# Encoder block: three sequence mixers, gated merge, top-k expert feed-forward

A Trainium2 kernel in raw Bass, and a series of changes to it. Each change is traced through the code, then its result is given.

Weights stream through four `raw` buffers as half-chunks: the sync queue loads them, ScalarE rounds them to `whi`, GpSimd makes `wlo`, and TensorE multiplies both parts into PSUM banks. Phases run in program order: input norms, memory attention, the `DIL_S` dilated-attention loop, the `HG` recurrent loop, the gated merge, the output projection, top-k selection and the expert sub-blocks. ScalarE evacuates banks, applies table functions and issues most stores, while VectorE does sums, maxima, reciprocals and low parts. A `Steps` object gives one engine in one phase a counting semaphore: every named step adds 1, and `wait` asks for that step's number in a given iteration. Other semaphores count DMAs by 16 and buffer hand-overs by 1.

## The inputs

The reference program's inputs, by name, type and shape:

~~~text
x: float32 [1, 512, 2048]
mem: float32 [1, 256, 2048]
g_mix: float32 [1, 2048]
w_in: float32 [1, 2048, 12800]
b_gate: float32 [1, 6144]
lb_fwd_logits: float32 [2, 768]
lb_bwd_logits: float32 [2, 768]
g_hgrn: float32 [1, 128]
w_mem_kv: float32 [1, 2048, 1024]
g_mem: float32 [1, 2048]
w_up: float32 [1, 2048, 2048]
w_out: float32 [1, 2048, 2048]
g_ffn: float32 [1, 2048]
w_peer_q: float32 [1, 2048, 2048]
peer_sub_keys: float32 [1, 2, 128, 128]
peer_u: float32 [1, 16384, 2048]
peer_v: float32 [1, 16384, 2048]
g_final: float32 [2048]
~~~

## The kernel

This version passes the check below. Parts that the changes do not touch are left out, as marked.

~~~python
from contextlib import ExitStack
import concourse.bass as bass
from concourse import mybir
ALU = mybir.AluOpType
ACT = mybir.ActivationFunctionType
F32 = mybir.dt.float32
F32R = mybir.dt.float32r
U32 = mybir.dt.uint32
I32 = mybir.dt.int32
AX_X = mybir.AxisListType.X
P = 128
D = 2048
KT = D // P
T = 512
TT = T // P
MEM = 256
MT = MEM // P
EPS = 1e-6
HG = 6
DIL_G = 3
DIL_S = 2
MH = 4
PH = 8
TOPK = 16
NK = 128
LEVELS = [64, 32, 16, 8, 4, 2, 1]
HT = 8
HW = HT * P
DMW = T + 3 * P
NEG = -3.0e38
N_KV = 2 * MH
N_MQ = MH
N_DIL = 3 * DIL_G
N_DIL_GATES = 3
N_D = N_DIL + N_DIL_GATES
N_HGC = 5
N_HG_GATES = 7
N_H = N_HGC + N_HG_GATES
N_GATE = 3 * KT
C_MQ = N_KV
C_D = C_MQ + N_MQ
C_H = C_D + DIL_S * N_D
C_UP = C_H + HG * N_H
C_OUT = C_UP + KT
C_PQ = C_OUT + KT
C_U = C_PQ + 2 * PH
C_V = C_U + NK
HALVES = 2 * (C_V + NK)
U_1, U_2, U_3, U_B, U_C = 24, 8, 8, 64, 24
TB = 32
NTB = T // TB
assert DIL_S * N_DIL_GATES + HG * N_HG_GATES == N_GATE
C_ID, C_ONE, C_DM = 0, P, 2 * P
C_SCAN = C_DM + 3 * DMW
C_IOTA = C_SCAN + TT * (P + 1)
C_IO16 = C_IOTA + P
C_SL = C_IO16 + TOPK
NCONST = C_SL + 12
P_MIX, P_MEM, P_FFN, P_FIN = 0, KT, 2 * KT, 3 * KT
P_BG = 4 * KT
P_LBF = P_BG + N_GATE
P_LBB = P_LBF + 2 * HG
P_HG = P_LBB + 2 * HG
NPRM = P_HG + 1
class Steps:
    def __init__(self, sem, names, base=0):
        self.sem, self.names, self.n = sem, list(names), len(names)
        self.where = {s: k + 1 for k, s in enumerate(self.names)}
        self.base, self.next = base, 0
        assert len(self.where) == self.n
    def done(self, instruction, name):
        assert self.names[self.next % self.n] == name, (self.names[self.next % self.n], name)
        self.next += 1
        instruction.then_inc(self.sem, 1)
    def at(self, name, it=0):
        return it * self.n + (self.base + self.where[name])
    def wait(self, eng, name, it=0):
        eng.wait_ge(self.sem, self.at(name, it))
    def wait_iterations(self, eng, it):
        eng.wait_ge(self.sem, it * self.n + self.base)
def norm_names():
    act = [f"sq{k}" for k in range(KT)] + ["sqrt"] + [f"hi{k}" for k in range(KT)]
    pe = [f"mm{k}" for k in range(KT)]
    dve = ["ms", "rcp"]
    for k in range(KT):
        dve += [f"xn{k}"] + ([f"lo{k - 1}"] if k else [])
    return act, pe, dve + [f"lo{KT - 1}"]
def mem_names():
    u = [(h, tt) for h in range(MH) for tt in range(TT)]
    pe = [f"vt{h}" for h in range(MH)] + [f"sc{h}{tt}" for h, tt in u[:2]]
    for k, (h, tt) in enumerate(u):
        pe += [f"pt{h}{tt}", f"pv{h}{tt}"] + ([f"sc{u[k + 2][0]}{u[k + 2][1]}"] if k + 2 < len(u) else [])
    dve = [f"vm{h}" for h in range(MH)]
    for h, tt in u:
        dve += [f"{s}{h}{tt}" for s in ("mx", "nm", "rc", "sp", "ev")] + ([f"ov{h}"] if tt == TT - 1 else [])
    return pe, dve, [f"ex{h}{tt}" for h, tt in u]
TRIPLES = [(tt, a) for tt in range(TT) for a in range(2)]
def dil_names():
    pe = [f"vt{g}" for g in range(3)]
    dve = ["slopes"] + [f"vp{g}{a}" for g in range(3) for a in range(2)]
    act = []
    for q in range(len(TRIPLES)):
        pe += [f"{s}{q}{g}" for s in ("sc", "pt", "pv") for g in range(3)]
        for g in range(3):
            dve += [f"sm{q}{g}", f"mx{q}{g}"]
        dve += [f"{s}{q}" for s in ("nm", "mm", "dd", "zs", "z", "rz", "w")]
        dve += [f"sp{q}{g}" for g in range(3)] + [f"ev{q}{g}" for g in range(3)]
        act += [f"ed{q}"] + [f"ex{q}{g}" for g in range(3)]
    return pe, dve + [f"od{g}" for g in range(3)], act
def hg_names():
    dve = ["par", "f0", "f1", "k0", "k1", "ks", "vn", "sc0", "sc1", "t00", "t01", "a0"]
    act = ["ln0", "ln1"]
    for l in range(7):
        if l < 6:
            dve += [f"t{l + 1}0", f"t{l + 1}1"]
        dve += [f"qo{l}", f"qe{l}", f"ke{l}", f"ko{l}"]
        if l:
            dve += [f"wait{l - 1}", f"cp{l - 1}"]
        act += [f"ee{l}", f"eo{l}"]
    dve += ["ts0", "ts1", "wait6", "cp6", "qs0", "ks0", "qs1", "ks1", "et0", "et1",
            "sf1", "sb2", "sf2", "sb1", "sf3", "sb0", "silu", "ms", "rcp", "o1", "o2"]
    act += ["dec", "x10", "x20", "x11", "x21", "sq", "sqrt"]
    pe = ["vt", "p0"] + [f"pl{l}" for l in range(7)] + ["kt0", "kt1", "u0", "u1", "o", "nm"]
    return pe, dve, act
def topk_names():
    dve = ["cp"]
    for w, s in ((0, "ma"), (1, "ia"), (None, "mr"), (2, "mb"), (3, "ib")):
        dve += [f"wait{w}"] * (w is not None) + [f"{s}{x}{p}" for x in range(TT) for p in range(2)]
    dve += ["if", "cand"]
    for w, s in ((4, "Ma"), (5, "Ia"), (None, "Mr"), (6, "Mb"), (7, "Ib")):
        dve += [f"wait{w}"] * (w is not None) + [f"{s}{x}" for x in range(TT)]
    return dve + ["sub", "hi", "lo", "hif", "lof", "eq0", "pr0", "out0", "eq1", "pr1", "out1"]
def encoder_block_kernel(nc, x_t, mem_t, const, level_mask, params, sub_keys_t,
                         w_kv, w_in, w_up, w_out, w_pq, w_u, w_v, out_t):
    ctx = ExitStack()
    with ctx:
        def sb(name, shape, dt=F32):
            return ctx.enter_context(nc.sbuf_tensor(name, shape, dt))
        def sem(name):
            return ctx.enter_context(nc.semaphore(name))
        def dram(name, shape):
            return nc.dram_tensor(name, shape, F32, kind="Internal").ap()
# ... lines 143 to 162 left out
        WA = 15400
        arena = sb("arena", [P, WA])
        ident = cst[:, C_ID:C_ID + P]
        ones = cst[:, C_ONE:C_ONE + P]
        dist = cst[:, C_DM:C_DM + 3 * DMW].rearrange("p (g w) -> p g w", g=3)
        scan_ones = cst[:, C_SCAN:C_SCAN + TT * (P + 1)]
        iota = cst[:, C_IOTA:C_IOTA + P]
        iota16 = cst[:, C_IO16:C_IO16 + TOPK]
        bank = [ctx.enter_context(nc.psum_tensor(f"bank{b}", [P, T], F32)) for b in range(8)]
        acc = bank[0:2]
        w_loaded = [sem(f"w_loaded{s}") for s in range(4)]
        w_hi_made = sem("w_hi_made")
        w_lo_made = sem("w_lo_made")
        half_done = sem("half_done")
        acc_free = sem("acc_free")
# ... lines 178 to 214 left out
        hid_product = sem("hid_product")
        hid_hi = sem("hid_hi")
        hid_lo = sem("hid_lo")
        y_added = sem("y_added")
        result_out = [sem(f"result_out{b}") for b in range(2)]
        na, npe, nd = norm_names()
        scaled_only = [s for s in nd if not s.startswith("lo")]
        norm = [(Steps(sem(f"norm_act{r}"), na), Steps(sem(f"norm_pe{r}"), npe),
                 Steps(sem(f"norm_dve{r}"), nd if r < 3 else scaled_only)) for r in range(4)]
        mp, md, ma = (Steps(sem(f"mem_{e}"), n) for e, n in zip(("pe", "dve", "act"), mem_names()))
        dp, dd, da = (Steps(sem(f"dil_{e}"), n) for e, n in zip(("pe", "dve", "act"), dil_names()))
        hp, hd, ha = (Steps(sem(f"hg_{e}"), n) for e, n in zip(("pe", "dve", "act"), hg_names()))
        UP = ["bg", "m1", "m2", "m3", "a1", "a2"]
        up = Steps(sem("merge_dve"), UP, 2 * len(UP))
        tk = Steps(sem("topk_dve"), topk_names())
        def carve(at, *shape):
            n = 1
            for k in shape:
                n *= k
            assert at + n <= WA, (at, shape)
            v = arena[:, at:at + n]
            names = "abcd"[:len(shape)]
            if len(shape) > 1:
                v = v.rearrange(f"p ({' '.join(names)}) -> p {' '.join(names)}",
                                **{k: s for k, s in zip(names[:-1], shape[:-1])})
            return v
        class Area:
            def __init__(self, at=0):
                self.at = at
            def __call__(self, *shape):
                v = carve(self.at, *shape)
                n = 1
                for k in shape:
                    n *= k
                self.at += n
                return v
# ... lines 251 to 348 left out
        def _(sp):
            def stream(w, first):
                skip = 4 if first == 0 else 0
                for s in range(skip):
                    sp.dma_start(raw[s][:], w[s]).then_inc(w_loaded[s], 16)
                with sp.Fori(skip // 4, w.shape[0] // 4) as i:
                    for s in range(4):
                        sp.wait_ge(w_lo_made, 4 * i + (first + s - 3))
                        sp.dma_start(raw[s][:], w[4 * i + s]).then_inc(w_loaded[s], 16)
            m = 0
            for w in (w_kv, w_in, w_up, w_out, w_pq, w_u, w_v):
                stream(w, m)
                m += w.shape[0]
            assert m == HALVES
        @block.gpsimd
        def _(pool):
            with pool.Fori(0, HALVES // 4) as i:
                for s in range(4):
                    pool.wait_ge(w_hi_made, 4 * i + (s + 1))
                    nc.gpsimd.tensor_tensor(wlo[s][:], raw[s][:], whi[s][:], ALU.subtract).then_inc(w_lo_made, 1)
        @block.scalar
        def _(act):
            A = nc.scalar
            def round_half(q, s, first=False):
                act.wait_ge(w_loaded[s], 16 * q + 16)
                if not first:
                    act.wait_ge(half_done, 4 * q + (s - 3))
                A.activation(whi[s][:], raw[s][:], ACT.Copy).then_inc(w_hi_made, 1)
            def ahead(n, i, per, part):
                m = 2 * n + 4 + part
                round_half(i * (per // 2) + m // 4, m % 4)
            def chunk_ready(n, i, per):
                act.wait_ge(half_done, i * (2 * per) + (2 * n + 2))
# ... lines 382 to 389 left out
            def norm_squares(r, src, width):
                na_, np_, _ = norm[r]
                for k in range(KT):
                    if k >= 2:
                        np_.wait(act, f"mm{k - 2}")
                    na_.done(A.activation(nsq[:, k % 2, 0:width], src[:, k], ACT.Square), f"sq{k}")
            def norm_root(r, width):
                norm[r][2].wait(act, "ms")
                norm[r][0].done(A.activation(nrm[:, 0:width], nrm[:, 0:width], ACT.Sqrt), "sqrt")
            def norm_hi(r, width):
                for k in range(KT):
                    norm[r][2].wait(act, f"xn{k}")
                    norm[r][0].done(A.activation(xhi[:, k, 0:width], ntmp[:, k % 2, 0:width], ACT.Copy), f"hi{k}")
# ... lines 403 to 436 left out
            md.wait(act, f"ov{MH - 1}")
            act.dma_start(mix_dram[2 * HG + MH - 1], om[:, (MH - 1) % 2]).then_inc(mem_out[(MH - 1) % 2], 16)
            def gate_chunk_out(n, i, per, b, waited, tile):
                act.wait_ge(gate_out[b], waited)
                A.activation(gst[:, b], acc[n % 2][:], ACT.Copy).then_inc(acc_free, 1)
            def gate_store(n, i, per, b, tile):
                act.wait_ge(acc_free, i * per + (n + 3))
                act.dma_start(gate_dram[tile], gst[:, b]).then_inc(gate_out[b], 16)
            with act.Fori(0, DIL_S) as i:
                for c in range(N_DIL):
# ... lines 447 to 451 left out
                    A.activation(qkv[:, c // 3, c % 3], acc[n % 2][:], ACT.Copy,
                                 scale=0.125 if c < 3 else 1.0).then_inc(acc_free, 1)
                    ahead(n, i, N_D, 1)
                for q in range(len(TRIPLES)):
# ... lines 456 to 468 left out
                dd.wait(act, "od2", i)
                act.dma_start(dil_tiles[i], od).then_inc(dil_out, 16)
            act.wait_ge(dil_out, 16 * DIL_S)
            act.wait_ge(mem_out[0], 32)
            act.wait_ge(mem_out[1], 32)
            act.wait_ge(pads_zero, 4)
            with act.Fori(0, HG) as i:
                for c in range(N_HGC):
# ... lines 477 to 480 left out
                    if c == 0:
                        hd.wait_iterations(act, i)
                        A.activation(hq, a_[:], ACT.Copy).then_inc(acc_free, 1)
                    elif c == 1:
                        A.activation(hv, a_[:], ACT.Copy).then_inc(acc_free, 1)
                    elif c < 4:
                        A.activation(hf[:, c - 2], a_[:], ACT.Sigmoid).then_inc(acc_free, 1)
# ... lines 488 to 495 left out
                for x in range(2 * N_HG_GATES):
# ... lines 497 to 513 left out
                    if x == 8:
                        hd.wait(act, "ts1", i)
                        ha.done(A.activation(hdec, hb[:, :, :, P], ACT.Exp), "dec")
                        for d in range(2):
                            if d:
                                hd.wait(act, "ks0", i)
                            ha.done(A.activation(he[:, 0].rearrange("p (a b) -> p a b", a=TT),
                                                 hb[:, d, :, 1 - d:P + 1 - d], ACT.Exp), f"x1{d}")
# ... lines 522 to 530 left out
                hd.wait(act, "o2", i)
                act.dma_start(mix_dram[i], hres).then_inc(hg_out, 16)
            act.dma_start(skt, sub_keys_t).then_inc(sub_keys_in, 16)
            act.wait_ge(hg_out, 16 * HG)
            act.wait_ge(gate_out[0], 16 * (2 * DIL_S + 4 * HG))
            act.wait_ge(gate_out[1], 16 * (DIL_S + 3 * HG))
            hd.wait_iterations(act, HG)
            act.dma_start(gt[:, 0], gate_cols[0]).then_inc(gate_in[0], 16)
            for k in range(4):
                act.dma_start(ob[:, k], mix_dram[k]).then_inc(mix_in[k], 16)
            act.wait_ge(half_done, 2 * C_UP)
            for k in range(KT):
                act.wait_ge(mix_in[k % 4], 16 * (k // 4 + 1))
                A.activation(xhi[:, k], ob[:, k % 4], ACT.Copy).then_inc(mix_hi, 1)
                if 1 <= k <= KT - 4:
                    act.wait_ge(mix_lo, k)
                    act.dma_start(ob[:, (k - 1) % 4], mix_dram[k + 3]).then_inc(mix_in[(k - 1) % 4], 16)
            def merge_tile(u, i, last):
                if not last:
                    up.wait_iterations(act, 2 * i + u)
                    act.dma_start(gt[:, 1 - u], gate_cols[2 * i + (u + 1)]).then_inc(gate_in[1 - u], 16)
                ahead(C_UP + u, i, 2, 0)
                act.wait_ge(gate_in[u], 16 * i + 16)
                up.wait(act, "bg", 2 * i + u)
                for b in range(3):
                    A.activation(gt[:, u, b], gt[:, u, b], ACT.Sigmoid, bias=bgc[:, u, b:b + 1]).then_inc(gates_made, 1)
                ahead(C_UP + u, i, 2, 1)
            E2 = KT // 2 - 1
            with act.Fori(0, E2) as i:
                for u in range(2):
                    merge_tile(u, i, False)
            merge_tile(0, E2, False)
            merge_tile(1, E2, True)
            up.wait_iterations(act, KT)
            act.wait_ge(mix_lo, KT)
            act.dma_start(xres[:, 0], x_t[:, 0]).then_inc(xres_in[0], 16)
            act.wait_ge(half_done, 2 * C_OUT)
            for k in range(KT):
                A.activation(xhi[:, k], merged[:, k], ACT.Copy).then_inc(merged_hi, 1)
            def out_tile(u, i, last):
                if not last:
                    act.wait_ge(out_read, 2 * i + u)
                    act.dma_start(xres[:, 1 - u], x_t[:, 2 * i + (u + 1)]).then_inc(xres_in[1 - u], 16)
                ahead(C_OUT + u, i, 2, 0)
                ahead(C_OUT + u, i, 2, 1)
            with act.Fori(0, E2) as i:
                for u in range(2):
                    out_tile(u, i, False)
            out_tile(0, E2, False)
            out_tile(1, E2, True)
            act.wait_ge(out_read, KT)
            act.dma_start(res_dram.rearrange("k p t -> p k t"), y).then_inc(residual_out, 16)
            norm_squares(2, y, T)
            norm_root(2, T)
            norm_hi(2, T)
            act.wait_ge(residual_out, 16)
            norm[2][2].wait(act, f"lo{KT - 1}")
            act.sem_inc(acc2_free, 2)
            with act.Fori(0, PH) as i:
                for u in range(2):
                    ahead(C_PQ + u, i, 2, 0)
                    chunk_ready(C_PQ + u, i, 2)
                    A.activation(qpt[:, u], acc[u][:], ACT.Copy).then_inc(acc2_free, 1)
                    ahead(C_PQ + u, i, 2, 1)
                for u in range(2):
                    act.wait_ge(score_done, 2 * i + (u + 1))
                    A.activation(scores[:, :, 2 * i + u], bank[2 + u][:].rearrange("p (a b) -> p a b", a=TT), ACT.Copy)\
                        .then_inc(score_saved, 1)
            def expert_chunk(c, i, per):
                n = C_U + c
                u = c % 2
                ahead(n, i, per, 0)
                chunk_ready(n, i, per)
                act.wait_ge(gelu_out[u], i * (8 * per) + 16 * (c // 2))
                A.activation(eg[:, u], acc[n % 2][:], ACT.Gelu).then_inc(acc2_free, 1)
                ahead(n, i, per, 1)
                act.wait_ge(acc2_free, i * per + (2 * PH + c + 3))
                act.dma_start(act_dram[i * per + c], eg[:, u]).then_inc(gelu_out[u], 16)
            def expert_chunks(first, count):
                with act.Fori(0, count // 2) as i:
                    for u in range(2):
                        expert_chunk(first + u, i, 2)
# ... lines 613 to 636 left out
            for b in range(2):
                act.wait_ge(gmat_out[b], 16 * (NTB // 2))
                act.wait_ge(gelu_out[b], 16 * (NK // 2))
            act.dma_start(y, res_dram.rearrange("k p t -> p k t")).then_inc(residual_in, 16)
            def load_gates(s, r):
                act.dma_start(gsb[:, r], gmat_dram[:, :, bass.ds(8 * s + 4 * r, 4), :]
                              .rearrange("b p j t -> p b (j t)")).then_inc(gmat_in[r], 16)
            def load_gelu(s, k):
                act.dma_start(agb[:, k % 2], act_dram[8 * s + k]).then_inc(gelu_in[k % 2], 16)
            def hidden(s, k, half):
                act.wait_ge(hid_product, 8 * s + (k + 1))
                A.activation(xhi[:, 8 * half + k], htmp[:, k % 2], ACT.Copy).then_inc(hid_hi, 1)
            for r in range(2):
                load_gates(0, r)
# ... lines 651 to 684 left out
            for k in range(KT):
                norm[3][2].wait(act, f"xn{k}")
                act.dma_start(out_t[k], ntmp[:, k % 2]).then_inc(result_out[k % 2], 16)
            for b in range(2):
                act.wait_ge(result_out[b], 16 * (KT // 2))
        @block.vector
        def _(dve):
            V = nc.vector
            dve.wait_ge(consts_in, 48)
            lgt = prm[:, P_LBF:P_LBF + 24].rearrange("p (d l h) -> p d l h", d=2, l=2)
            sh = lbs[:, 0:24].rearrange("p (d l h) -> p d l h", d=2, l=2)
            ex = lbs[:, 24:48].rearrange("p (d l h) -> p d l h", d=2, l=2)
            mx = lbs[:, 48:60].rearrange("p (d h) -> p d h", d=2)
            sm = lbs[:, 60:72].rearrange("p (d h) -> p d h", d=2)
            count = [0]
            def pause(steps, after, name, it):
                steps.wait(dve, after, it)
                steps.done(V.memset(small[:, 76:77], 0.0), name)
            def link(ins):
                count[0] += 1
                ins.then_inc(lb_dve, 1)
                dve.wait_ge(lb_dve, count[0])
            link(V.tensor_tensor(mx[:, 0], lgt[:, 0, 0], lgt[:, 0, 1], ALU.max))
            link(V.tensor_tensor(mx[:, 1], lgt[:, 1, 0], lgt[:, 1, 1], ALU.max))
# ... lines 709 to 711 left out
            def norm_rest(r, src, width, gcol, outputs):
                na_, np_, nd_ = norm[r]
                b = bank[7 - r % 2]
                np_.wait(dve, f"mm{KT - 1}")
                nd_.done(V.tensor_scalar(nrm[:, 0:width], b[:, 0:width], 1.0 / D, EPS, ALU.mult, ALU.add), "ms")
                na_.wait(dve, "sqrt")
                nd_.done(V.reciprocal(nrm[:, 0:width], nrm[:, 0:width]), "rcp")
                nd_.wait(dve, "rcp")
                def lo(k):
                    na_.wait(dve, f"hi{k}")
                    nd_.done(V.tensor_tensor(xlo[:, k, 0:width], ntmp[:, k % 2, 0:width],
                                             xhi[:, k, 0:width], ALU.subtract), f"lo{k}")
                for k in range(KT):
                    if not outputs and k >= 2:
                        dve.wait_ge(result_out[k % 2], 16 * (k // 2))
                    if outputs and k >= 2:
                        nd_.wait(dve, f"lo{k - 2}")
                    nd_.done(V.scalar_tensor_tensor(ntmp[:, k % 2, 0:width], src[:, k], prm[:, gcol + k:gcol + k + 1],
                                                    nrm[:, 0:width], ALU.mult, ALU.mult), f"xn{k}")
                    if outputs and k:
                        lo(k - 1)
                if outputs:
                    lo(KT - 1)
            dve.wait_ge(mem_in, 16)
            norm_rest(0, src_mem, MEM, P_MEM, True)
            dve.wait_ge(lb_act, 1)
            for d in range(2):
                link(V.tensor_tensor(sm[:, d], ex[:, d, 0], ex[:, d, 1], ALU.add))
            link(V.reciprocal(sm, sm))
# ... lines 741 to 751 left out
            for h in range(MH):
                for tt in range(TT):
# ... lines 754 to 757 left out
                    md.done(V.tensor_scalar(mxs[:, 2 + u:3 + u], mxs[:, u:u + 1], -float(P) ** -0.5, None, ALU.mult),
                            f"nm{h}{tt}")
                    ma.wait(dve, f"ex{h}{tt}")
                    md.done(V.reciprocal(mxs[:, 6 + u:7 + u], mxs[:, 4 + u:5 + u]), f"rc{h}{tt}")
                    md.wait(dve, f"rc{h}{tt}")
# ... lines 763 to 775 left out
            with dve.Fori(0, DIL_S) as i:
# ... lines 777 to 784 left out
                for q, (tt, a_) in enumerate(TRIPLES):
# ... lines 786 to 808 left out
                    for g in range(3):
                        dp.wait(dve, f"pt{q}{g}", i)
                        dd.done(V.tensor_copy(ptd[:, g], bank[2 + g][:].rearrange("p (a b) -> p a b", a=TT)),
                                f"ev{q}{g}")
                dve.wait_ge(dil_out, 16 * i)
                dp.wait(dve, f"pv{len(TRIPLES) - 1}2", i)
                for g in range(3):
                    dd.done(V.tensor_copy(od[:, g], bank[5 + g][:]), f"od{g}")
            dd.wait_iterations(dve, DIL_S)
            dve.wait_ge(dil_out, 16 * DIL_S)
            dp.wait(dve, f"pv{len(TRIPLES) - 1}2", DIL_S - 1)
            for d in range(2):
                V.memset(hlf[:, d, :, 0:1], 0.0).then_inc(pads_zero, 1)
            V.memset(hst, 0.0).then_inc(pads_zero, 1)
            with dve.Fori(0, HG) as i:
                hd.done(V.tensor_copy(hpar, lbt[:, i]), "par")
# ... lines 825 to 842 left out
                def level_diff(l):
                    L = LEVELS[l]
# ... lines 845 to 851 left out
                                                ALU.subtract), f"t{l}{d}")
                level_diff(0)
                hp.wait(dve, "p0", i)
                hd.done(V.tensor_copy(ham, bank[3][:].rearrange("p (a b) -> p a b", a=TT)), "a0")
                def keep_level(l):
                    hp.wait(dve, f"pl{l}", i)
                    pause(hd, f"cp{l - 1}" if l else "a0", f"wait{l}", i)
                    hd.done(V.copy_predicated(ham, lmask[:, l:l + 1, :].broadcast_to([P, TT, P]),
                                              bank[4 + l % 2][:].rearrange("p (a b) -> p a b", a=TT)), f"cp{l}")
                for l in range(7):
                    L = LEVELS[l]
                    if l < 6:
                        level_diff(l + 1)
# ... lines 865 to 867 left out
                    def half(ap, odd):
                        return ap.rearrange("p (m c) -> p m c", c=2 * L)[:, :, L * odd:L * odd + L]
# ... lines 870 to 904 left out
                hd.done(V.tensor_tensor(hsg, hsg, hgt, ALU.mult), "silu")
                hp.wait(dve, "nm", i)
                hd.done(V.tensor_scalar(hr, bank[3][:], 1.0 / P, EPS, ALU.mult, ALU.add), "ms")
                ha.wait(dve, "sqrt", i)
                hd.done(V.reciprocal(hr, hr), "rcp")
                hd.wait(dve, "rcp", i)
                dve.wait_ge(hg_out, 16 * i)
                hd.done(V.scalar_tensor_tensor(hres, bank[2][:], prm[:, P_HG:P_HG + 1], hr, ALU.mult, ALU.mult), "o1")
                hd.wait(dve, "o1", i)
                hd.done(V.tensor_tensor(hres, hres, hsg, ALU.mult), "o2")
            for k in range(KT):
                dve.wait_ge(mix_hi, k + 1)
                V.tensor_tensor(xlo[:, k], ob[:, k % 4], xhi[:, k], ALU.subtract).then_inc(mix_lo, 1)
            dve.wait_ge(hg_out, 16 * HG)
            dve.sem_inc(up.sem, 2 * len(UP))
            bg_v = prm[:, P_BG:P_BG + N_GATE].rearrange("p (b j) -> p b j", b=3)
            with dve.Fori(0, KT // 2) as i:
                for u in range(2):
                    j = 2 * i + u
                    dve.wait_ge(gates_made, 6 * i + 3 * u)
                    up.done(V.tensor_copy(bgc[:, u], bg_v[:, :, 2 * i + u]), "bg")
                    dve.wait_ge(gates_made, 6 * i + (3 * u + 3))
                    dve.wait_ge(half_done, 4 * i + (2 * C_UP + 2 * u + 2))
                    bk = bank[3 * u:3 * u + 3]
                    up.done(V.tensor_tensor(merged[:, 2 * i + u], gt[:, u, 0], bk[0][:], ALU.mult), "m1")
                    up.done(V.tensor_tensor(umul[:, 0], gt[:, u, 1], bk[1][:], ALU.mult), "m2")
                    up.done(V.tensor_tensor(umul[:, 1], gt[:, u, 2], bk[2][:], ALU.mult), "m3")
                    up.wait(dve, "m2", j)
                    up.done(V.tensor_tensor(merged[:, 2 * i + u], merged[:, 2 * i + u], umul[:, 0], ALU.add), "a1")
                    up.wait(dve, "a1", j)
                    up.done(V.tensor_tensor(merged[:, 2 * i + u], merged[:, 2 * i + u], umul[:, 1], ALU.add), "a2")
            for k in range(KT):
                dve.wait_ge(merged_hi, k + 1)
                V.tensor_tensor(xlo[:, k], merged[:, k], xhi[:, k], ALU.subtract).then_inc(merged_lo, 1)
            with dve.Fori(0, KT // 2) as i:
                for u in range(2):
                    dve.wait_ge(xres_in[u], 16 * i + 16)
                    dve.wait_ge(half_done, 4 * i + (2 * C_OUT + 2 * u + 2))
                    dve.wait_ge(merged_lo, KT)
                    V.tensor_tensor(y[:, 2 * i + u], xres[:, u], acc[u][:], ALU.add).then_inc(out_read, 1)
            dve.wait_ge(out_read, KT)
            norm_rest(2, y, T, P_FFN, True)
            with dve.Fori(0, PH) as i:
                dve.wait_ge(score_saved, 2 * i + 2)
                tk.wait_iterations(dve, i)
                pairs = [(x, p) for x in range(TT) for p in range(2)]
                tk.done(V.tensor_copy(sw, scores[:, :, bass.ds(2 * i, 2), :]), "cp")
                pause(tk, "cp", "wait0", i)
                for x, p in pairs:
                    tk.done(V.max(v16[:, x, p, 0:8], sw[:, x, p]), f"ma{x}{p}")
                pause(tk, "ma31", "wait1", i)
                for x, p in pairs:
                    tk.done(V.max_index(i16[:, x, p, 0:8], v16[:, x, p, 0:8], sw[:, x, p]), f"ia{x}{p}")
                for x, p in pairs:
                    tk.done(V.match_replace(sw2[:, x, p], v16[:, x, p, 0:8], sw[:, x, p], NEG), f"mr{x}{p}")
                pause(tk, "mr31", "wait2", i)
                for x, p in pairs:
                    tk.done(V.max(v16[:, x, p, 8:16], sw2[:, x, p]), f"mb{x}{p}")
                pause(tk, "mb31", "wait3", i)
                for x, p in pairs:
                    tk.done(V.max_index(i16[:, x, p, 8:16], v16[:, x, p, 8:16], sw2[:, x, p]), f"ib{x}{p}")
                tk.wait(dve, "ib31", i)
                tk.done(V.tensor_copy(i16f, i16), "if")
                tk.done(V.tensor_tensor(cand, v16[:, :, 0].unsqueeze(3).broadcast_to([P, TT, TOPK, TOPK]),
                                        v16[:, :, 1].unsqueeze(2).broadcast_to([P, TT, TOPK, TOPK]), ALU.add), "cand")
                pause(tk, "cand", "wait4", i)
                cf = cand.rearrange("p a b c -> p a (b c)")
                cf2 = cand2.rearrange("p a b c -> p a (b c)")
                for x in range(TT):
                    tk.done(V.max(best[:, x, 0:8], cf[:, x]), f"Ma{x}")
                pause(tk, "Ma3", "wait5", i)
                for x in range(TT):
                    tk.done(V.max_index(pos[:, x, 0:8], best[:, x, 0:8], cf[:, x]), f"Ia{x}")
                for x in range(TT):
                    tk.done(V.match_replace(cf2[:, x], best[:, x, 0:8], cf[:, x], NEG), f"Mr{x}")
                pause(tk, "Mr3", "wait6", i)
                for x in range(TT):
                    tk.done(V.max(best[:, x, 8:16], cf2[:, x]), f"Mb{x}")
                pause(tk, "Mb3", "wait7", i)
                for x in range(TT):
                    tk.done(V.max_index(pos[:, x, 8:16], best[:, x, 8:16], cf2[:, x]), f"Ib{x}")
                tk.done(V.tensor_tensor(sel[:, 2, :, bass.ds(TOPK * i, TOPK)], best,
                                        best[:, :, 0:1].broadcast_to([P, TT, TOPK]), ALU.subtract), "sub")
                tk.wait(dve, "Ib3", i)
                tk.done(V.tensor_scalar(phi, pos, 4, None, ALU.logical_shift_right), "hi")
                tk.done(V.tensor_scalar(plo, pos, 15, None, ALU.bitwise_and), "lo")
                tk.wait(dve, "lo", i)
                tk.done(V.tensor_copy(phif, phi), "hif")
                tk.done(V.tensor_copy(plof, plo), "lof")
# ... lines 994 to 1016 left out
            dve.wait_ge(sel_saved, 4)
            V.tensor_tensor(glo[:], gtt, ghi[:], ALU.subtract).then_inc(sel_saved, 1)
            dve.wait_ge(sel_saved, 5)
            with dve.Fori(0, NTB // 2) as i:
                for b in range(2):
# ... lines 1022 to 1025 left out
                    for g in range(8):
                        q = 8 * b + g
                        dve.wait_ge(gmat_done, 16 * i + q - 1) if q >= 1 else dve.wait_ge(gmat_done, 16 * i)
                        for x in range(4):
                            t, slot = 4 * g + x, 4 * (q % 2) + x
# ... lines 1031 to 1037 left out
            def product(s, k):
                dve.wait_ge(gmat_in[k // 4], 16 * s + 16)
                dve.wait_ge(gelu_in[k % 2], 64 * s + 16 * (k // 2 + 1))
                if not (isinstance(s, int) and s == 0 and k < 2):
                    dve.wait_ge(hid_lo, 8 * s + (k - 1))
                g4 = gsb[:, k // 4].rearrange("p b (j t) -> p b j t", j=4)
                V.tensor_tensor(htmp[:, k % 2].rearrange("p (b t) -> p b t", b=NTB),
                                agb[:, k % 2].rearrange("p (b t) -> p b t", b=NTB), g4[:, :, k % 4], ALU.mult)\
                    .then_inc(hid_product, 1)
            def low_part(s, k, half):
                dve.wait_ge(hid_hi, 8 * s + (k + 1))
                V.tensor_tensor(xlo[:, 8 * half + k], htmp[:, k % 2], xhi[:, 8 * half + k], ALU.subtract)\
                    .then_inc(hid_lo, 1)
# ... lines 1051 to 1054 left out
            def sub_block_add(s, par, prepare):
                for x in range(KT):
                    if prepare and x % 2 == 0:
                        product(s + 1, x // 2)
                    dve.wait_ge(half_done, KT * s + (2 * C_V + x + 1))
                    if not (isinstance(s, int) and s == 0):
                        dve.wait_ge(y_added, KT * s + (x + 1 - KT))
                    V.tensor_tensor(y[:, x], y[:, x], acc[x % 2][:], ALU.add).then_inc(y_added, 1)
                    if prepare and x % 2:
                        low_part(s + 1, x // 2, 1 - par)
# ... lines 1065 to 1074 left out
        def _(pe):
            M = nc.tensor
            def half(m, s, out, tiles, k0, first, last, width=T):
                pe.wait_ge(w_lo_made, m + 1)
                for k in tiles:
                    h, l = xhi[:, k0 + k, 0:width], xlo[:, k0 + k, 0:width]
                    f, e = first and k == tiles[0], last and k == tiles[-1]
                    M.matmul(out, whi[s][:, k], h, start=f, stop=False)
                    M.matmul(out, whi[s][:, k], l, start=False, stop=False)
                    ins = M.matmul(out, wlo[s][:, k], h, start=False, stop=e)
                return ins
            def chunk_half(n, i, per, x, width=T, k0=0):
                s = (2 * n + x) % 4
                half(i * (2 * per) + (2 * n + x), s, acc[n % 2][:, 0:width], list(range(8)), 8 * x, x == 0, x == 1,
                     width).then_inc(half_done, 1)
            def take_acc(n, i, per):
                pe.wait_ge(acc_free, i * per + (n + 1))
            def take_acc2(n, i, per):
                pe.wait_ge(acc2_free, i * per + (n - C_PQ + 1))
            def norm_sums(r, width):
                na_, np_, _ = norm[r]
                for k in range(KT):
                    na_.wait(pe, f"sq{k}")
                    np_.done(M.matmul(bank[7 - r % 2][:, 0:width], ones, nsq[:, k % 2, 0:width],
                                      start=(k == 0), stop=(k == KT - 1)), f"mm{k}")
# ... lines 1100 to 1122 left out
            def mem_scores(k):
                h, tt = units[k]
                if k >= 2:
                    ma.wait(pe, f"ex{units[k - 2][0]}{units[k - 2][1]}")
                mp.done(M.matmul(bank[2 + k % 2][:, 0:MEM], qm[:, h, P * tt:P * tt + P], kvm[:, h],
                                 start=True, stop=True), f"sc{h}{tt}")
# ... lines 1129 to 1149 left out
            with pe.Fori(0, DIL_S) as i:
# ... lines 1151 to 1160 left out
                for q, (tt, a_) in enumerate(TRIPLES):
                    for g in range(3):
                        dd.wait(pe, f"ev{q - 1}{g}" if q else f"vp{g}1", i)
                        r = slice(64 * a_, 64 * a_ + 64)
                        dp.done(M.matmul(bank[2 + g][:], qkv[r, 0, g, P * tt:P * tt + P], qkv[r, 1, g],
# ... lines 1166 to 1176 left out
                    for g in range(3):
# ... lines 1178 to 1181 left out
                        dp.done(ins, f"pv{q}{g}")
            dd.wait_iterations(pe, DIL_S)
            with pe.Fori(0, HG) as i:
                for c in range(N_HGC):
# ... lines 1186 to 1188 left out
                def per_tile(out, lhs, rhs, name):
                    for tt in range(TT):
                        ins = M.matmul(out[:, P * tt:P * tt + P], lhs[:, P * tt:P * tt + P],
                                       rhs[:, P * tt:P * tt + P], start=True, stop=True)
                    hp.done(ins, name)
                for x in range(2 * N_HG_GATES):
# ... lines 1195 to 1207 left out
                    if 0 <= l < 7:
                        hd.wait(pe, f"ko{l}", i)
                        if l >= 2:
                            hd.wait(pe, f"cp{l - 2}", i)
                        per_tile(bank[4 + l % 2], hkl[:, l % 2], hql[:, l % 2], f"pl{l}")
                    if x == 10:
# ... lines 1214 to 1238 left out
                        ha.wait(pe, "sq", i)
                        hp.done(M.matmul(bank[3][:], ones, hosq, start=True, stop=True), "nm")
            pe.wait_ge(acc_free, C_UP + 2)
            hd.wait_iterations(pe, HG)
            with pe.Fori(0, KT // 2) as i:
                for u in range(2):
                    up.wait(pe, "m3", 2 * i + (u - 2))
                    bk = [b[:] for b in bank[3 * u:3 * u + 3]]
                    m = 4 * i + (2 * C_UP + 2 * u)
                    pe.wait_ge(mix_lo, 8)
                    half(m, 2 * u, bk[0], range(6), 0, True, True)
                    half(m, 2 * u, bk[1], range(6, 8), 0, True, False).then_inc(half_done, 1)
                    pe.wait_ge(mix_lo, KT)
                    half(m + 1, 2 * u + 1, bk[1], range(4), 8, False, True)
                    half(m + 1, 2 * u + 1, bk[2], range(4, 8), 8, True, True).then_inc(half_done, 1)
            up.wait(pe, "m3", KT - 1)
            with pe.Fori(0, KT // 2) as i:
                for u in range(2):
                    if u == 0:
                        pe.wait_ge(out_read, 2 * i)
                    for x in range(2):
                        pe.wait_ge(merged_lo, 8 * x + 8)
# ... lines 1261 to 1263 left out
            with pe.Fori(0, PH) as i:
                def scores_of(u):
                    pe.wait_ge(acc2_free, 2 * i + (u + 3))
                    pe.wait_ge(score_saved, 2 * i)
                    for tt in range(TT):
                        ins = M.matmul(bank[2 + u][:, P * tt:P * tt + P], qpt[:, u, P * tt:P * tt + P], skt[:, u],
                                       start=True, stop=True)
                    ins.then_inc(score_done, 1)
                for u in range(2):
                    take_acc2(C_PQ + u, i, 2)
                    for x in range(2):
                        norm[2][2].wait(pe, f"lo{8 * x + 7}")
                        chunk_half(C_PQ + u, i, 2, x)
                        if u == 1 and x == 0:
                            scores_of(0)
                scores_of(1)
            def expert_chunks(first, count):
                with pe.Fori(0, count // 2) as i:
                    for u in range(2):
                        n = C_U + first + u
                        take_acc2(n, i, 2)
                        for x in range(2):
                            chunk_half(n, i, 2, x)
# ... lines 1287 to 1295 left out
            with pe.Fori(0, NTB // 2) as i:
                for c in range(8):
                    n = C_U + first + c
                    take_acc2(n, i, 8)
                    for x in range(2):
                        chunk_half(n, i, 8, x)
                        q = 2 * c + x
                        pe.wait_ge(onehots, 16 * i + (q + 1))
                        pe.wait_ge(gmat_saved, 16 * i + (q - 1) if q else 16 * i)
                        for k in range(4):
                            o = bank[2 + q % 2][:, P * k:P * k + P]
# ... lines 1307 to 1312 left out
            def sub_block_products(s, par):
                for x in range(KT):
                    if not (isinstance(s, int) and s == 0 and x < 2):
                        pe.wait_ge(y_added, KT * s + (x - 1))
                    pe.wait_ge(hid_lo, 8 * s + 8)
                    m = KT * s + (2 * C_V + x)
                    half(m, (2 * C_V + x) % 4, acc[x % 2][:], list(range(8)), 8 * par, True, True)\
                        .then_inc(half_done, 1)
# ... lines 1321 to 1349 left out
def kernel(**inputs):
# ... lines 1351 to 1355 left out
    def cols(v):
        return v.reshape(-1, P).T
    def rows(v):
        return np.ascontiguousarray(v.T.reshape(KT, P, -1).transpose(1, 0, 2))
    def halves(w):
        n = w.shape[1] // P
        return np.ascontiguousarray(w.reshape(2, HT, P, n, P).transpose(3, 0, 2, 1, 4)).reshape(2 * n, P, HT, P)
# ... lines 1363 to 1393 left out
    args = [nc.dram_tensor(n, x.shape, _mybir.dt.from_np(x.dtype), kind="ExternalInput").ap()
            for n, x in arrays.items()]
    out = nc.dram_tensor("out_t", [KT, P, T], _mybir.dt.float32, kind="ExternalOutput").ap()
# ... lines 1397 to 1401 left out
~~~

## The check

Each version is built for the chip and then run in the instruction-level simulator with its race detector on. The run must end, and the outputs must be finite and agree with the reference within bounds. A version can fail by a data race (a PSUM bank conflict among them), a semaphore race, a deadlock, NaN or inf, wrong values, a read of memory that it has not written, or a refusal by the build. The simulator fills memory that was never written with NaN and refuses most reads of bytes that still belong to an earlier tile.

## Change 1, to the kernel above

~~~diff
--- before.py
+++ after.py
@@ -115,20 +115,20 @@
             dve += [f"t{l + 1}0", f"t{l + 1}1"]
         dve += [f"qo{l}", f"qe{l}", f"ke{l}", f"ko{l}"]
         if l:
-            dve += [f"wait{l - 1}", f"cp{l - 1}"]
+            dve += [f"cp{l - 1}"]
         act += [f"ee{l}", f"eo{l}"]
-    dve += ["ts0", "ts1", "wait6", "cp6", "qs0", "ks0", "qs1", "ks1", "et0", "et1",
+    dve += ["ts0", "ts1", "cp6", "qs0", "ks0", "qs1", "ks1", "et0", "et1",
             "sf1", "sb2", "sf2", "sb1", "sf3", "sb0", "silu", "ms", "rcp", "o1", "o2"]
     act += ["dec", "x10", "x20", "x11", "x21", "sq", "sqrt"]
     pe = ["vt", "p0"] + [f"pl{l}" for l in range(7)] + ["kt0", "kt1", "u0", "u1", "o", "nm"]
     return pe, dve, act
 def topk_names():
     dve = ["cp"]
-    for w, s in ((0, "ma"), (1, "ia"), (None, "mr"), (2, "mb"), (3, "ib")):
-        dve += [f"wait{w}"] * (w is not None) + [f"{s}{x}{p}" for x in range(TT) for p in range(2)]
+    for s in ("ma", "ia", "mr", "mb", "ib"):
+        dve += [f"{s}{x}{p}" for x in range(TT) for p in range(2)]
     dve += ["if", "cand"]
-    for w, s in ((4, "Ma"), (5, "Ia"), (None, "Mr"), (6, "Mb"), (7, "Ib")):
-        dve += [f"wait{w}"] * (w is not None) + [f"{s}{x}" for x in range(TT)]
+    for s in ("Ma", "Ia", "Mr", "Mb", "Ib"):
+        dve += [f"{s}{x}" for x in range(TT)]
     return dve + ["sub", "hi", "lo", "hif", "lof", "eq0", "pr0", "out0", "eq1", "pr1", "out1"]
 def encoder_block_kernel(nc, x_t, mem_t, const, level_mask, params, sub_keys_t,
                          w_kv, w_in, w_up, w_out, w_pq, w_u, w_v, out_t):
@@ -697,9 +697,6 @@
             mx = lbs[:, 48:60].rearrange("p (d h) -> p d h", d=2)
             sm = lbs[:, 60:72].rearrange("p (d h) -> p d h", d=2)
             count = [0]
-            def pause(steps, after, name, it):
-                steps.wait(dve, after, it)
-                steps.done(V.memset(small[:, 76:77], 0.0), name)
             def link(ins):
                 count[0] += 1
                 ins.then_inc(lb_dve, 1)
@@ -718,9 +715,12 @@
                 nd_.done(V.reciprocal(nrm[:, 0:width], nrm[:, 0:width]), "rcp")
                 nd_.wait(dve, "rcp")
                 def lo(k):
-                    na_.wait(dve, f"hi{k}")
-                    nd_.done(V.tensor_tensor(xlo[:, k, 0:width], ntmp[:, k % 2, 0:width],
-                                             xhi[:, k, 0:width], ALU.subtract), f"lo{k}")
+                    if outputs:
+                        na_.wait(dve, f"hi{k}")
+                        nd_.done(V.tensor_tensor(xlo[:, k, 0:width], ntmp[:, k % 2, 0:width],
+                                                 xhi[:, k, 0:width], ALU.subtract), f"lo{k}")
+                    else:
+                        nd_.done(V.nop(), f"lo{k}")
                 for k in range(KT):
                     if not outputs and k >= 2:
                         dve.wait_ge(result_out[k % 2], 16 * (k // 2))
@@ -855,7 +855,7 @@
                 hd.done(V.tensor_copy(ham, bank[3][:].rearrange("p (a b) -> p a b", a=TT)), "a0")
                 def keep_level(l):
                     hp.wait(dve, f"pl{l}", i)
-                    pause(hd, f"cp{l - 1}" if l else "a0", f"wait{l}", i)
+                    hd.wait(dve, f"cp{l - 1}" if l else "a0", i)
                     hd.done(V.copy_predicated(ham, lmask[:, l:l + 1, :].broadcast_to([P, TT, P]),
                                               bank[4 + l % 2][:].rearrange("p (a b) -> p a b", a=TT)), f"cp{l}")
                 for l in range(7):
@@ -949,39 +949,39 @@
                 tk.wait_iterations(dve, i)
                 pairs = [(x, p) for x in range(TT) for p in range(2)]
                 tk.done(V.tensor_copy(sw, scores[:, :, bass.ds(2 * i, 2), :]), "cp")
-                pause(tk, "cp", "wait0", i)
+                tk.wait(dve, "cp", i)
                 for x, p in pairs:
                     tk.done(V.max(v16[:, x, p, 0:8], sw[:, x, p]), f"ma{x}{p}")
-                pause(tk, "ma31", "wait1", i)
                 for x, p in pairs:
+                    tk.wait(dve, f"ma{x}{p}", i)
                     tk.done(V.max_index(i16[:, x, p, 0:8], v16[:, x, p, 0:8], sw[:, x, p]), f"ia{x}{p}")
                 for x, p in pairs:
                     tk.done(V.match_replace(sw2[:, x, p], v16[:, x, p, 0:8], sw[:, x, p], NEG), f"mr{x}{p}")
-                pause(tk, "mr31", "wait2", i)
                 for x, p in pairs:
+                    tk.wait(dve, f"mr{x}{p}", i)
                     tk.done(V.max(v16[:, x, p, 8:16], sw2[:, x, p]), f"mb{x}{p}")
-                pause(tk, "mb31", "wait3", i)
                 for x, p in pairs:
+                    tk.wait(dve, f"mb{x}{p}", i)
                     tk.done(V.max_index(i16[:, x, p, 8:16], v16[:, x, p, 8:16], sw2[:, x, p]), f"ib{x}{p}")
                 tk.wait(dve, "ib31", i)
                 tk.done(V.tensor_copy(i16f, i16), "if")
                 tk.done(V.tensor_tensor(cand, v16[:, :, 0].unsqueeze(3).broadcast_to([P, TT, TOPK, TOPK]),
                                         v16[:, :, 1].unsqueeze(2).broadcast_to([P, TT, TOPK, TOPK]), ALU.add), "cand")
-                pause(tk, "cand", "wait4", i)
+                tk.wait(dve, "cand", i)
                 cf = cand.rearrange("p a b c -> p a (b c)")
                 cf2 = cand2.rearrange("p a b c -> p a (b c)")
                 for x in range(TT):
                     tk.done(V.max(best[:, x, 0:8], cf[:, x]), f"Ma{x}")
-                pause(tk, "Ma3", "wait5", i)
                 for x in range(TT):
+                    tk.wait(dve, f"Ma{x}", i)
                     tk.done(V.max_index(pos[:, x, 0:8], best[:, x, 0:8], cf[:, x]), f"Ia{x}")
                 for x in range(TT):
                     tk.done(V.match_replace(cf2[:, x], best[:, x, 0:8], cf[:, x], NEG), f"Mr{x}")
-                pause(tk, "Mr3", "wait6", i)
                 for x in range(TT):
+                    tk.wait(dve, f"Mr{x}", i)
                     tk.done(V.max(best[:, x, 8:16], cf2[:, x]), f"Mb{x}")
-                pause(tk, "Mb3", "wait7", i)
                 for x in range(TT):
+                    tk.wait(dve, f"Mb{x}", i)
                     tk.done(V.max_index(pos[:, x, 8:16], best[:, x, 8:16], cf2[:, x]), f"Ib{x}")
                 tk.done(V.tensor_tensor(sel[:, 2, :, bass.ds(TOPK * i, TOPK)], best,
                                         best[:, :, 0:1].broadcast_to([P, TT, TOPK]), ALU.subtract), "sub")
~~~

The change drops the `pause` memsets and their `wait` steps, waits directly on the producing steps in `keep_level` and the top-k loop, and adds a `V.nop()` branch to `lo`. Two things are to be checked: whether the order of `done` calls still matches `hg_names` and `topk_names`, and whether every reader of `v16`, `best`, `sw2` and `cf2` still follows a wait covering its producer.

`hg_names` loses `wait0` to `wait6`, and each of the seven `keep_level` levels loses the one `pause` whose `done` signed that name just before `cp{l}`. `topk_names` loses `wait0` to `wait7`, and the loop loses eight `pause` calls at those positions. The 74 names left run `cp`, eight each of `ma`, `ia`, `mr`, `mb`, `ib`, then `if`, `cand` and the rest, as the `done` calls do. `lo` is called only under `outputs`, so `V.nop()` is never issued.

Every step of `hd` and `tk` adds 1 from VectorE's queue, which the Trainium skill's PSUM page calls strict FIFO. `V.max` on `sw` follows the wait for `cp`. Each `max_index` waits for its `ma{x}{p}`, and the last such wait, for `ma31`, precedes every `match_replace`. `mb` waits for the `mr{x}{p}` that wrote `sw2`, and `ib` for `mb{x}{p}`; `cand` follows `ib31`.

`Ia{x}` waits for `Ma{x}`, `Mb{x}` for the `Mr{x}` that wrote `cf2`, and `Ib{x}` for `Mb{x}`, so `sub` reads `best` after `Mb3`. In `keep_level`, `cp{l}` waits for `ham`'s previous writer. Each reader stays covered.

Verdict: it passes the check.

Result: the version passed the check.

## Change 2, on top of change 1

~~~diff
--- before.py
+++ after.py
@@ -168,6 +168,23 @@
         scan_ones = cst[:, C_SCAN:C_SCAN + TT * (P + 1)]
         iota = cst[:, C_IOTA:C_IOTA + P]
         iota16 = cst[:, C_IO16:C_IO16 + TOPK]
+        class Carve:
+            def __init__(self, at=0):
+                self.at = at
+            def __call__(self, *shape):
+                n = 1
+                for s in shape:
+                    n *= s
+                v = arena[:, self.at:self.at + n]
+                self.at += n
+                assert self.at <= WA, self.at
+                if len(shape) == 2:
+                    v = v.rearrange("p (a b) -> p a b", a=shape[0])
+                elif len(shape) == 3:
+                    v = v.rearrange("p (a b c) -> p a b c", a=shape[0], b=shape[1])
+                elif len(shape) == 4:
+                    v = v.rearrange("p (a b c d) -> p a b c d", a=shape[0], b=shape[1], c=shape[2])
+                return v
         bank = [ctx.enter_context(nc.psum_tensor(f"bank{b}", [P, T], F32)) for b in range(8)]
         acc = bank[0:2]
         w_loaded = [sem(f"w_loaded{s}") for s in range(4)]
@@ -218,9 +235,8 @@
         y_added = sem("y_added")
         result_out = [sem(f"result_out{b}") for b in range(2)]
         na, npe, nd = norm_names()
-        scaled_only = [s for s in nd if not s.startswith("lo")]
-        norm = [(Steps(sem(f"norm_act{r}"), na), Steps(sem(f"norm_pe{r}"), npe),
-                 Steps(sem(f"norm_dve{r}"), nd if r < 3 else scaled_only)) for r in range(4)]
+        norm = [(Steps(sem(f"norm_act{r}"), na), Steps(sem(f"norm_pe{r}"), npe), Steps(sem(f"norm_dve{r}"), nd))
+                for r in range(4)]
         mp, md, ma = (Steps(sem(f"mem_{e}"), n) for e, n in zip(("pe", "dve", "act"), mem_names()))
         dp, dd, da = (Steps(sem(f"dil_{e}"), n) for e, n in zip(("pe", "dve", "act"), dil_names()))
         hp, hd, ha = (Steps(sem(f"hg_{e}"), n) for e, n in zip(("pe", "dve", "act"), hg_names()))
@@ -547,11 +563,11 @@
                     act.dma_start(ob[:, (k - 1) % 4], mix_dram[k + 3]).then_inc(mix_in[(k - 1) % 4], 16)
             def merge_tile(u, i, last):
                 if not last:
-                    up.wait_iterations(act, 2 * i + u)
+                    up.wait_iterations(act, 2 * i + (u - 2))
                     act.dma_start(gt[:, 1 - u], gate_cols[2 * i + (u + 1)]).then_inc(gate_in[1 - u], 16)
                 ahead(C_UP + u, i, 2, 0)
                 act.wait_ge(gate_in[u], 16 * i + 16)
-                up.wait(act, "bg", 2 * i + u)
+                up.wait(act, "bg", 2 * i + (u - 2))
                 for b in range(3):
                     A.activation(gt[:, u, b], gt[:, u, b], ACT.Sigmoid, bias=bgc[:, u, b:b + 1]).then_inc(gates_made, 1)
                 ahead(C_UP + u, i, 2, 1)
@@ -561,7 +577,7 @@
                     merge_tile(u, i, False)
             merge_tile(0, E2, False)
             merge_tile(1, E2, True)
-            up.wait_iterations(act, KT)
+            up.wait_iterations(act, KT - 2)
             act.wait_ge(mix_lo, KT)
             act.dma_start(xres[:, 0], x_t[:, 0]).then_inc(xres_in[0], 16)
             act.wait_ge(half_done, 2 * C_OUT)
@@ -715,23 +731,17 @@
                 nd_.done(V.reciprocal(nrm[:, 0:width], nrm[:, 0:width]), "rcp")
                 nd_.wait(dve, "rcp")
                 def lo(k):
-                    if outputs:
-                        na_.wait(dve, f"hi{k}")
-                        nd_.done(V.tensor_tensor(xlo[:, k, 0:width], ntmp[:, k % 2, 0:width],
-                                                 xhi[:, k, 0:width], ALU.subtract), f"lo{k}")
-                    else:
-                        nd_.done(V.nop(), f"lo{k}")
+                    na_.wait(dve, f"hi{k}")
+                    nd_.done(V.tensor_tensor(xlo[:, k, 0:width], ntmp[:, k % 2, 0:width],
+                                             xhi[:, k, 0:width], ALU.subtract), f"lo{k}")
                 for k in range(KT):
                     if not outputs and k >= 2:
                         dve.wait_ge(result_out[k % 2], 16 * (k // 2))
-                    if outputs and k >= 2:
-                        nd_.wait(dve, f"lo{k - 2}")
                     nd_.done(V.scalar_tensor_tensor(ntmp[:, k % 2, 0:width], src[:, k], prm[:, gcol + k:gcol + k + 1],
                                                     nrm[:, 0:width], ALU.mult, ALU.mult), f"xn{k}")
-                    if outputs and k:
+                    if k:
                         lo(k - 1)
-                if outputs:
-                    lo(KT - 1)
+                lo(KT - 1)
             dve.wait_ge(mem_in, 16)
             norm_rest(0, src_mem, MEM, P_MEM, True)
             dve.wait_ge(lb_act, 1)
@@ -920,7 +930,7 @@
             bg_v = prm[:, P_BG:P_BG + N_GATE].rearrange("p (b j) -> p b j", b=3)
             with dve.Fori(0, KT // 2) as i:
                 for u in range(2):
-                    j = 2 * i + u
+                    j = 2 * i + (u - 2)
                     dve.wait_ge(gates_made, 6 * i + 3 * u)
                     up.done(V.tensor_copy(bgc[:, u], bg_v[:, :, 2 * i + u]), "bg")
                     dve.wait_ge(gates_made, 6 * i + (3 * u + 3))
@@ -1242,7 +1252,7 @@
             hd.wait_iterations(pe, HG)
             with pe.Fori(0, KT // 2) as i:
                 for u in range(2):
-                    up.wait(pe, "m3", 2 * i + (u - 2))
+                    up.wait(pe, "m3", 2 * i + (u - 4))
                     bk = [b[:] for b in bank[3 * u:3 * u + 3]]
                     m = 4 * i + (2 * C_UP + 2 * u)
                     pe.wait_ge(mix_lo, 8)
@@ -1251,7 +1261,7 @@
                     pe.wait_ge(mix_lo, KT)
                     half(m + 1, 2 * u + 1, bk[1], range(4), 8, False, True)
                     half(m + 1, 2 * u + 1, bk[2], range(4, 8), 8, True, True).then_inc(half_done, 1)
-            up.wait(pe, "m3", KT - 1)
+            up.wait(pe, "m3", KT - 3)
             with pe.Fori(0, KT // 2) as i:
                 for u in range(2):
                     if u == 0:
~~~

The change adds a `Carve` class, gives all four norms the full `nd` steps with one unconditional `lo`, drops the `lo{k - 2}` wait, and lowers the `up` iteration indices by two. Two things are to be checked: whether some instruction signals each `hi{k}` that `lo` awaits in `norm[3]`, and whether the `up` waits, with base `2 * len(UP)`, still cover the steps they guard.

In `norm[3]` VectorE now issues `xn0`, `xn1`, `lo0`, `xn2`, and `lo0` waits for `hi0`. `xn2` also needs `result_out[0]` at 16, from the first pass of the store loop to `out_t[k]`. A `norm_hi(3, T)` ahead of that loop would need `xn2` before any store. Without one ahead, the loop's third pass waits for `xn2` behind `lo0`. Either way both engines stop.

For `up`, `dve.sem_inc(up.sem, 2 * len(UP))` starts the count at 12, and tile 0's `bg` makes it 13. The lowered `bg` wait asks for -12 + 12 + 1 = 1, so the sigmoid can read `bgc` unwritten.

Both places come late. `norm_rest(0, src_mem, MEM, P_MEM, True)` runs first. There `lo0` reads `ntmp[:, 0]` and the next instruction, `xn2`, writes that slot. With the `lo{k - 2}` wait gone, the last wait is for `hi0`, which proves VectorE's steps only up to `xn0`. With no wait or explicit drain between the two, this overwrite races with the read.

Verdict: it fails with a data race.

Result: the version failed with a data race.

~~~text
RaceCondition: Single-core race (core 0)
WRITE(arena) without proper synchronization with prior op READ(arena) which is DVE instruction #11, but this WRITE is only synchronized with DVE instructions through #9.
Prior Instruction I-3102 : DVE TensorTensor wait:S[norm_act0]>=18 out=[dt.float32r@x_lo_set:[[8192, 128], [1, 256]]] in=[dt.float32@arena_set+13312:[[15400, 128], [1, 256]], dt.float32r@x_hi_set:[[8192, 128], [1, 256]]] op=AluOpType.subtract  update:S[norm_dve0]++1
[cut]
~~~

## Change 3, on top of change 1

~~~diff
--- before.py
+++ after.py
@@ -168,6 +168,23 @@
         scan_ones = cst[:, C_SCAN:C_SCAN + TT * (P + 1)]
         iota = cst[:, C_IOTA:C_IOTA + P]
         iota16 = cst[:, C_IO16:C_IO16 + TOPK]
+        class Carve:
+            def __init__(self, at=0):
+                self.at = at
+            def __call__(self, *shape):
+                n = 1
+                for s in shape:
+                    n *= s
+                v = arena[:, self.at:self.at + n]
+                self.at += n
+                assert self.at <= WA, self.at
+                if len(shape) == 2:
+                    v = v.rearrange("p (a b) -> p a b", a=shape[0])
+                elif len(shape) == 3:
+                    v = v.rearrange("p (a b c) -> p a b c", a=shape[0], b=shape[1])
+                elif len(shape) == 4:
+                    v = v.rearrange("p (a b c d) -> p a b c d", a=shape[0], b=shape[1], c=shape[2])
+                return v
         bank = [ctx.enter_context(nc.psum_tensor(f"bank{b}", [P, T], F32)) for b in range(8)]
         acc = bank[0:2]
         w_loaded = [sem(f"w_loaded{s}") for s in range(4)]
@@ -218,9 +235,8 @@
         y_added = sem("y_added")
         result_out = [sem(f"result_out{b}") for b in range(2)]
         na, npe, nd = norm_names()
-        scaled_only = [s for s in nd if not s.startswith("lo")]
-        norm = [(Steps(sem(f"norm_act{r}"), na), Steps(sem(f"norm_pe{r}"), npe),
-                 Steps(sem(f"norm_dve{r}"), nd if r < 3 else scaled_only)) for r in range(4)]
+        norm = [(Steps(sem(f"norm_act{r}"), na), Steps(sem(f"norm_pe{r}"), npe), Steps(sem(f"norm_dve{r}"), nd))
+                for r in range(4)]
         mp, md, ma = (Steps(sem(f"mem_{e}"), n) for e, n in zip(("pe", "dve", "act"), mem_names()))
         dp, dd, da = (Steps(sem(f"dil_{e}"), n) for e, n in zip(("pe", "dve", "act"), dil_names()))
         hp, hd, ha = (Steps(sem(f"hg_{e}"), n) for e, n in zip(("pe", "dve", "act"), hg_names()))
@@ -547,11 +563,11 @@
                     act.dma_start(ob[:, (k - 1) % 4], mix_dram[k + 3]).then_inc(mix_in[(k - 1) % 4], 16)
             def merge_tile(u, i, last):
                 if not last:
-                    up.wait_iterations(act, 2 * i + u)
+                    up.wait_iterations(act, 2 * i + (u - 2))
                     act.dma_start(gt[:, 1 - u], gate_cols[2 * i + (u + 1)]).then_inc(gate_in[1 - u], 16)
                 ahead(C_UP + u, i, 2, 0)
                 act.wait_ge(gate_in[u], 16 * i + 16)
-                up.wait(act, "bg", 2 * i + u)
+                up.wait(act, "bg", 2 * i + (u - 2))
                 for b in range(3):
                     A.activation(gt[:, u, b], gt[:, u, b], ACT.Sigmoid, bias=bgc[:, u, b:b + 1]).then_inc(gates_made, 1)
                 ahead(C_UP + u, i, 2, 1)
@@ -561,10 +577,11 @@
                     merge_tile(u, i, False)
             merge_tile(0, E2, False)
             merge_tile(1, E2, True)
-            up.wait_iterations(act, KT)
+            up.wait_iterations(act, KT - 2)
             act.wait_ge(mix_lo, KT)
             act.dma_start(xres[:, 0], x_t[:, 0]).then_inc(xres_in[0], 16)
             act.wait_ge(half_done, 2 * C_OUT)
+            up.wait(act, "a2", KT - 3)
             for k in range(KT):
                 A.activation(xhi[:, k], merged[:, k], ACT.Copy).then_inc(merged_hi, 1)
             def out_tile(u, i, last):
@@ -724,14 +741,11 @@
                 for k in range(KT):
                     if not outputs and k >= 2:
                         dve.wait_ge(result_out[k % 2], 16 * (k // 2))
-                    if outputs and k >= 2:
-                        nd_.wait(dve, f"lo{k - 2}")
                     nd_.done(V.scalar_tensor_tensor(ntmp[:, k % 2, 0:width], src[:, k], prm[:, gcol + k:gcol + k + 1],
                                                     nrm[:, 0:width], ALU.mult, ALU.mult), f"xn{k}")
-                    if outputs and k:
+                    if k:
                         lo(k - 1)
-                if outputs:
-                    lo(KT - 1)
+                lo(KT - 1)
             dve.wait_ge(mem_in, 16)
             norm_rest(0, src_mem, MEM, P_MEM, True)
             dve.wait_ge(lb_act, 1)
@@ -920,7 +934,7 @@
             bg_v = prm[:, P_BG:P_BG + N_GATE].rearrange("p (b j) -> p b j", b=3)
             with dve.Fori(0, KT // 2) as i:
                 for u in range(2):
-                    j = 2 * i + u
+                    j = 2 * i + (u - 2)
                     dve.wait_ge(gates_made, 6 * i + 3 * u)
                     up.done(V.tensor_copy(bgc[:, u], bg_v[:, :, 2 * i + u]), "bg")
                     dve.wait_ge(gates_made, 6 * i + (3 * u + 3))
@@ -1242,7 +1256,7 @@
             hd.wait_iterations(pe, HG)
             with pe.Fori(0, KT // 2) as i:
                 for u in range(2):
-                    up.wait(pe, "m3", 2 * i + (u - 2))
+                    up.wait(pe, "m3", 2 * i + (u - 4))
                     bk = [b[:] for b in bank[3 * u:3 * u + 3]]
                     m = 4 * i + (2 * C_UP + 2 * u)
                     pe.wait_ge(mix_lo, 8)
@@ -1251,7 +1265,7 @@
                     pe.wait_ge(mix_lo, KT)
                     half(m + 1, 2 * u + 1, bk[1], range(4), 8, False, True)
                     half(m + 1, 2 * u + 1, bk[2], range(4, 8), 8, True, True).then_inc(half_done, 1)
-            up.wait(pe, "m3", KT - 1)
+            up.wait(pe, "m3", KT - 3)
             with pe.Fori(0, KT // 2) as i:
                 for u in range(2):
                     if u == 0:
~~~

The change adds a `Carve` class, gives every norm the full `nd` steps, drops the `lo{k - 2}` wait, lowers the `up` iteration indices by two, and adds an `a2` wait before `merged` is copied. Two things are to be checked: whether each `xn{k}` overwrites `ntmp[:, k % 2]` only after its readers finish, and whether the `up` waits, with base `2 * len(UP)`, cover the steps they guard.

`norm_rest(0, src_mem, MEM, P_MEM, True)` issues `xn0`, `xn1`, `lo0`, `xn2`. `xn0` fills `ntmp[:, 0]`, which ScalarE's `hi0` and VectorE's `lo0` then read, and `xn2` writes it again. VectorE waits for `hi0` before `lo0`, so the scalar read is over by then, and that wait also proves `xn0`. Between `lo0` and `xn2` no wait is left once `nd_.wait(dve, f"lo{k - 2}")` is dropped. Queue position alone does not order these two VectorE instructions, so the write to slot 0 is unordered against the read in `lo0`: a data race in the first norm.

For `up`, the count starts at 12 and tile 0's `bg` makes it 13, but the wait at index -2 asks for 1. The new `a2` wait asks for 13 * 6 + 12 + 6 = 96, while tile 15 ends at 108, so `merged` tiles 14 and 15 are uncovered.

In `norm[3]`, `lo` now issues `V.nop()`, whose increment can fire while earlier work is in flight, as the Trainium skill's PSUM page says of nops. All these faults come after the first norm, whose race is met first.

Verdict: it fails with a data race.

Result: the version failed with a data race.

~~~text
RaceCondition: Single-core race (core 0)
WRITE(arena) without proper synchronization with prior op READ(arena) which is DVE instruction #11, but this WRITE is only synchronized with DVE instructions through #9.
Prior Instruction I-3103 : DVE TensorTensor wait:S[norm_act0]>=18 out=[dt.float32r@x_lo_set:[[8192, 128], [1, 256]]] in=[dt.float32@arena_set+13312:[[15400, 128], [1, 256]], dt.float32r@x_hi_set:[[8192, 128], [1, 256]]] op=AluOpType.subtract  update:S[norm_dve0]++1
[cut]
~~~
